# A change to a kernel

A Trainium2 kernel in raw Bass. Each change is traced through the code before it is run; then its result is given, and at the end why.

## The inputs

From the reference program:

~~~python
D_MODEL = 1024
BATCH = 1
SEQ = 256
DEPTH = 2
N_A = DEPTH // 2
N_B = DEPTH - N_A
POOL_WINDOWS = (2, 4, 8, 16)
POOL_GROUPS = len(POOL_WINDOWS)
GC = D_MODEL // POOL_GROUPS
N_HEADS = 16
HEAD_DIM = D_MODEL // N_HEADS
D_FF = 4 * D_MODEL
Q_BLOCK = 128
EPS = 1e-6
DEPTH_2 = 1
D_MIX = D_MODEL
D_CONV = D_MIX // 2
D_ATTN = D_MIX - D_CONV
CONV_WIDTH = 3
CONV_GROUPS = 8
HEAD_DIM_2 = 64
V_DIM = 2 * HEAD_DIM_2
N_HEADS_2 = D_ATTN // V_DIM
Q_WIDTH = N_HEADS_2 * 2 * HEAD_DIM_2
D_IN = 3 * D_CONV + 2 * Q_WIDTH + N_HEADS_2 * V_DIM
N_EXPERT_GROUPS = 4
EXPERTS_PER_GROUP = 8
TOP_K = 2
D_EXPERT = D_MODEL // 2
_drawn_inputs = setup_inputs
def setup_inputs(seed=0):
    out = dict(first_inputs(seed))
    for name, value in second_inputs(seed + 1).items():
        if name != "x":
            out[name + "_2"] = value
    return out
def setup_inputs(seed=0):
    import zlib
    import numpy as np
    out = dict(_drawn_inputs(seed))
    spreads = {}
    factors = {'attn_norm_g_2': 3.504,
     'conv_out_g_2': 12.953,
     'q_norm_g_2': 7.354,
     'k_norm_g_2': 8.0,
     'lambda_q1_2': 6.329,
     'lambda_k1_2': 5.414,
     'lambda_q2_2': 4.479,
     'lambda_k2_2': 8.0,
     'attn_subln_g_2': 8.0,
     'ffn_norm_g_2': 4.293}
    for name, (base, spread) in spreads.items():
        noise = np.random.default_rng([zlib.crc32(name.encode()), seed]).standard_normal(out[name].shape)
        drawn = base * np.exp(spread * noise) if base else spread * noise
        out[name] = __import__('jax').numpy.asarray(drawn.astype(out[name].dtype))
    for name, factor in factors.items():
        out[name] = (out[name] * factor).astype(out[name].dtype)
    return out
~~~

## The kernel

This version passes the check below. Parts that the changes do not touch are left out, as marked.

~~~python
from contextlib import ExitStack
import concourse.bass as bass
import numpy as np
from concourse import mybir
P = 128
D = 1024
T = 256
TT = T // P
KD = D // P
FF = 4096
COLS = 512
EPS = 1e-6
# ... lines 13 to 25 left out
CHUNK = 4096
CPB = 12
ALU = mybir.AluOpType
ACT = mybir.ActivationFunctionType
F32 = mybir.dt.float32
F32R = mybir.dt.float32r
I32 = mybir.dt.int32
AX = mybir.AxisListType
C_IDENT, C_NTRI, C_NONE, C_STRICT, C_CAUSAL, C_BEFORE, C_ONES, C_BLOCK, C_IOTA, C_RANK, C_END = (
    0, 128, 256, 384, 512, 640, 768, 896, 1024, 1056, 1064)
def shape_constants():
    i = np.arange(P)
    row, col = i[:, None], i[None, :]
    c = np.zeros((P, C_END), np.float32)
    c[:, C_IDENT:C_IDENT + P] = row == col
    c[:, C_NTRI:C_NTRI + P] = -1.0 * (row >= col)
    c[:, C_NONE:C_NONE + P] = -1.0
    c[:, C_STRICT:C_STRICT + P] = np.where(row >= col, NEG, 0.0)
    c[:, C_CAUSAL:C_CAUSAL + P] = np.where(col > row, NEG, 0.0)
    c[:, C_BEFORE:C_BEFORE + P] = row < col
    c[:, C_ONES:C_ONES + P] = 1.0
    c[:, C_BLOCK:C_BLOCK + P] = (row // 64 == col // 64) / 64.0
    c[:, C_IOTA:C_IOTA + SLOTS] = np.arange(1, SLOTS + 1)[None, :]
    c[:, C_RANK:C_RANK + NE] = (NE - np.arange(NE))[None, :]
    t = np.arange(T)
    pool = np.zeros((P, len(WINDOWS), TT, T), np.float32)
    for w, win in enumerate(WINDOWS):
        m = ((t[:, None] <= t[None, :]) & (t[:, None] > t[None, :] - win)) / np.minimum(t + 1, win)[None, :]
        m = m - np.eye(T)
        pool[:, w] = m.reshape(TT, P, T).transpose(1, 0, 2)
    return c, np.concatenate([pool[:, :, 0, :P + max(WINDOWS)].reshape(P, -1), pool[:, :, 1, P:].reshape(P, -1)], axis=1)
S_GAINS, S_POOLG, S_QKG, S_CONVW, S_CONVG, S_SUBG, S_LAM, S_ROUTER, SMALL_END = (
    0, 48, 56, 58, 70, 74, 202, 458, 458 + KD * (NG + NG * NE))
def pack_small(a):
    def every(v):
        return np.broadcast_to(v.reshape(1, -1), (P, v.size))
    pieces = [a[n][i].reshape(P, KD) for n, i in (("mlp_pre_g", 0), ("kv_norm_g", slice(None)), ("mix_pre_g", 1), ("mlp_pre_g", 1),
                                                  ("attn_norm_g_2", 0), ("ffn_norm_g_2", 0))]
    pieces.append(a["mix_pre_g"][0].reshape(KD, P).T)
    pieces += [np.tile(a[n][0], 2).reshape(P, 1) for n in ("q_norm_g_2", "k_norm_g_2")]
    pieces += [a["conv_w_2"][0, i].reshape(4, P).T for i in range(3)]
    pieces.append(a["conv_out_g_2"][0].reshape(4, P).T)
    pieces.append(every(a["attn_subln_g_2"][0]))
    pieces += [every(a[n][0]) for n in ("lambda_q1_2", "lambda_k1_2", "lambda_q2_2", "lambda_k2_2")]
    pieces.append(np.concatenate([a["w_router_group_2"][0].reshape(P, KD, NG), a["w_router_expert_2"][0].reshape(P, KD, NG * NE)],
                                 axis=2).reshape(P, -1))
    return np.ascontiguousarray(np.concatenate(pieces, axis=1))
N_POOL = 0
N_MLP = (1, 25)
N_KV = 17
N_WO = 23
N_IN = 41
N_WOUT = 47
N_MOE = 49
ROW_CHUNKS = {N_KV, N_KV + 1, N_WO, N_WO + 1, N_IN, N_IN + 1, N_IN + 2, N_WOUT, N_WOUT + 1}
PAIRS = RING // 2
PAIR_ITERS = FF // COLS // PAIRS
QI = 4 * RING
AHEAD = 2
BAND = P + max(WINDOWS)
HALVES = (1, 3, 4)
EDGE_CHUNKS = (N_KV, N_MLP[1], N_IN)
GATED = 12
OUT = 24
# ... lines 90 to 95 stand in the diff
    if p < OUT:
        return N_IN + 3 + (p - GATED) % 3, (p - GATED) // 3
    return N_WOUT + (p - OUT) // 4, p % 4
def ring_place(m, first):
    return m if first and m < EARLY[0] else m - len(EARLY)
def former(m, first):
    place = ring_place(m, first) - MOE_RING
    return place if first and place < EARLY[0] else place + len(EARLY)
def split_count(n):
    if N_IN + 3 <= n < N_IN + 6:
        return 4 * (N_IN - 1) + GATED + 9 + (n - N_IN - 3) + 1
    return 4 * n
MOE_RING = 2 * RING
MOE_SLOTS = (1, 2, 7, 3, 0, 4, 5, 6)
EARLY = (3, 4)
MOE_UNROLL = 2
MOE_FRONT = [len(range(q, N_MOE, RING)) for q in range(RING)] + [0] * RING
def build(nc, a, out):
    ctx = ExitStack()
    with ctx:
        def sem(name):
            return ctx.enter_context(nc.semaphore(name))
        top = [-(-nc.sbuf_base // 64) * 64]
        def at(name, shape, offset, dt=F32):
            return nc.alloc_sbuf_tensor_at(name, shape, dt, offset=offset)
        def region(nbytes):
            base = top[0]
            top[0] += -(-nbytes // 64) * 64
            return base
        def sb(name, shape, dt=F32):
            return at(name, shape, region(4 * int(np.prod(shape[1:]))), dt)
        K = 1024
        consts = sb("consts", [P, C_END])
        identr = sb("identr", [P, P], F32R)
        strictr = sb("strictr", [P, P], F32R)
        x = sb("x", [P, TT, D])
        h = sb("h", [P, TT, D])
        packed = sb("packed", [P, SMALL_END])
        gains = packed[:, S_GAINS:S_POOLG].rearrange("p (g k) -> p g k", k=KD)
        poolg = packed[:, S_POOLG:S_QKG]
        qkg = packed[:, S_QKG:S_CONVW]
        convw = packed[:, S_CONVW:S_CONVG].rearrange("p (i m) -> p i m", m=4)
        convg = packed[:, S_CONVG:S_SUBG]
        subg = packed[:, S_SUBG:S_LAM]
        lamv = packed[:, S_LAM:S_ROUTER].rearrange("p (i d) -> p i d", d=64)
        wr = packed[:, S_ROUTER:SMALL_END].rearrange("p (k e) -> p k e", k=KD)
        row = sb("row", [P, D])
        qg8 = sb("qg8", [P, 1])
        lam = sb("lam", [P, 8])
        ss = sb("ss", [P, 2])
        ss4 = sb("ss4", [P, 4])
        ms = sb("ms", [P, 2])
        lnv = sb("lnv", [P, 2])
        r0 = sb("r0", [P, 2])
        r1 = sb("r1", [P, 2])
        rstd = sb("rstd", [P, 2])
        rstd2 = sb("rstd2", [P, 2])
        rstd2s = sb("rstd2s", [P, 2])
        rows = sb("rows", [P, T])
        st2 = sb("st2", [P, 2, 8])
        qkst = sb("qkst", [P, 4, 16])
        inv_sum = sb("inv_sum", [P, UNITS])
        sub = sb("sub", [P, 6, 8])
        small = sb("small", [P, 320])
# ... lines 160 to 196 left out
        ps = ctx.enter_context(nc.psum_tensor("ps", [P, 8, COLS], F32))
# ... lines 198 to 210 left out
        before = consts[:, C_BEFORE:C_BEFORE + P]
# ... lines 212 to 234 left out
        a2T = h[:, 1, COLS:D].rearrange("p (b t) -> p b t", b=2)
# ... lines 236 to 239 left out
        S = moe[:, 512:768]
# ... lines 241 to 338 left out
        a2T_done = sem("a2T_done")
        a2T_ready = sem("a2T_ready")
# ... lines 341 to 348 left out
        o2T_ready = sem("o2T_ready")
# ... lines 350 to 540 left out
        def _(pe):
# ... lines 542 to 740 left out
            def project(m, tokens=range(TT)):
                for s in tokens:
                    for half in range(2):
                        last = mm3(acc[:, s, half * COLS:(half + 1) * COLS],
                                   [q[:, m, s * P:(s + 1) * P] for q in (mixT_hi, mixT_lo)],
                                   [q[:, m % 4, half * COLS:(half + 1) * COLS] for q in (w_hi, w_lo)],
                                   m == 0, m == KD - 1)
                if 1 in tokens:
                    last.then_inc(quarters_used, 1)
                elif m == KD - 1:
                    last.then_inc(half_done, 1)
            pe.wait_ge(prob_ready, PAIRED)
            for m in range(4):
# ... lines 754 to 756 left out
                project(m)
            pe.wait_ge(oT_ready, KD)
            for s in range(TT):
                for m in range(4, KD):
                    if s == 0:
                        split(N_WO + 1, m % 4)
                    project(m, [s])
            mlp(1, 2, 6)
            def mean_squares(f):
                pe.wait_ge(sq2_ready, f + 1)
                if f:
                    pe.wait_ge(ms2_ready, f)
                mm(ps[:, 5, 0:T], blockmean, sq2[:, f * T:(f + 1) * T], start=True, stop=True).then_inc(ms2_done, 1)
            def turn_heads(i):
                pe.wait_ge(qk_scaled, i + 1)
                for s in range(TT):
                    for m in range(4):
                        last = nc.tensor.transpose(ps[:, (4, 0)[i] + s, m * P:(m + 1) * P],
                                                   qk_tokens[i][:, s * COLS + m * P:s * COLS + (m + 1) * P], ident)
                    last.then_inc(qk_turned, 1)
            def scores2(u):
                s, hd = u // 4, u % 4
                nk = (s + 1) * P
                if u == 0:
                    pe.wait_ge(qk_ready, 4)
                else:
                    pe.wait_ge(e2_ready, 2 * u)
                for c in range(2):
                    mm(ps[:, c, 0:nk], q2n[64 * c:64 * c + 64, hd, s * P:(s + 1) * P],
                       k2n[64 * c:64 * c + 64, hd, 0:nk], start=True, stop=False)
                for c in range(2):
                    last = mm(ps[:, c, s * P:nk], ident, causal, start=False, stop=True)
                last.then_inc(s2_done, 1)
            def turn2(u):
                s = u // 4
                pe.wait_ge(a2_ready, u + 1)
                if u >= 1:
                    pe.wait_ge(a2T_ready, u)
                for b in range(s + 1):
                    last = nc.tensor.transpose(ps[:, 2, b * P:(b + 1) * P], a2[:, u % 2, b * P:(b + 1) * P], ident)
                last.then_inc(a2T_done, 1)
            def out2(u):
                s, hd = u // 4, u % 4
                if u == 0:
                    pe.wait_ge(v2_ready, 2)
                pe.wait_ge(a2T_ready, u + 1)
                for b in range(s + 1):
                    last = mm(ps[:, 6 + s, hd * VD:(hd + 1) * VD], a2T[:, u % 2, b * P:(b + 1) * P],
                              v2[:, b, hd * VD:(hd + 1) * VD], start=(b == 0), stop=(b == s))
                if hd == 3:
                    last.then_inc(o2_done, 1)
            def turn_output(s):
                pe.wait_ge(o2n_ready, s + 1)
                pe.wait_ge(conv_gated, 4) if s == 0 else pe.wait_ge(ms2_ready, 4)
                for hd in range(4):
                    last = nc.tensor.transpose(ps[:, 4 + s, hd * P:(hd + 1) * P], o2[:, s, hd * VD:(hd + 1) * VD], ident)
                last.then_inc(o2T_done, 1)
            def bank_free(p):
                r, f = (p - 2 - GATED) % 3, (p - 2 - GATED) // 3
                return (xc_ready, cu_ready, conv_gated)[r], f + 1
            keep_busy(7, 11)
            turn_half(h, 0, h_ready, 3, 4)
            keep_busy(7, 8)
            token_half(ps[:, 0, :], 0, 3, N_IN, 4 * (N_IN - 1) + 1)
            turn_half(h, 1, h_ready, 4, 6)
            keep_busy(3, 8)
            token_half(ps[:, 1, :], 1, 3, N_IN, 4 * (N_IN - 1) + 1)
            for p in range(4, OUT + 4):
# ... lines 825 to 831 stand in the diff
                if p < GATED:
                    token_major([ps[:, (2 if p < 8 else 6) + s, :] for s in range(TT)], p % 4)
                elif p < OUT:
                    if p >= GATED + 2:
                        pe.wait_ge(*bank_free(p))
                    channel_major(ps[:, 3 + p % 2, 0:T], p % 4, (hT_hi, hT_lo))
                else:
                    pe.wait_ge(cT_ready, p - OUT + 1)
                    project(p - OUT)
                if p - 2 in UNIT_STEP and p != OUT:
                    out2(UNIT_STEP[p - 2])
                if p - 1 in UNIT_STEP:
# ... lines 844 to 861 stand in the diff
                pe.wait_ge(rT_lo, s + 1)
                pe.wait_ge(rT_hi, s + 1)
                for k in range(KD):
                    last = mm(logits(s), xrT[:, k, s * P:(s + 1) * P], wr[:, k, :], start=(k == 0), stop=(k == KD - 1))
                last.then_inc(lg_done, 1)
            def seed(s, half):
                mm(acc[:, s, half * COLS:(half + 1) * COLS], ident, x[:, s, half * COLS:(half + 1) * COLS], start=True, stop=True)
            seed(0, 0)
            turn_half(x, 1, x_ready, 10, 6)
            router(0)
            router(1)
            seed(0, 1)
            keep_busy(7, 15)
            pe.wait_ge(ind_ready, 1)
            mm(wk(1)[:, 0:32], before, ind[:, 0, :], start=True, stop=True)
            mm(wk(1)[:, 64:96], ones, ind[:, 0, :], start=True, stop=False)
            mm(wk(1)[:, 64:96], before, ind[:, 1, :], start=False, stop=True)
            mm(wk(1)[:, 128:160], ones, ind[:, 0, :], start=True, stop=False)
            mm(wk(1)[:, 128:160], ones, ind[:, 1, :], start=False, stop=True).then_inc(pos_done, 1)
            keep_busy(7, 3)
            pe.wait_ge(h_ready, 6)
            def experts(it, i2, u, first=False, last_pair=False):
                opening, closing = first and u == 0, last_pair and u == MOE_UNROLL - 1
                def chunk(c):
                    data, loaded, loads, place = moe_slot(u * CPB + c, first)
                    pe.wait_ge(loaded, i2 * (16 * loads) + 16 * place)
                    return data
                def gather(pair):
                    for k in (2 * pair, 2 * pair + 1):
                        for s in range(TT):
                            last = mm(slot_tokens(k, opening), h[:, s, k:D:KD], G[:, s, :], start=(s == 0), stop=(s == TT - 1))
                    last.then_inc(xg_done, 1)
                def turn_weights():
                    pe.wait_ge(Gw_ready, it + 1)
                    for s in range(TT):
                        last = nc.tensor.transpose(wk(1)[:, s * P:(s + 1) * P], Gw[:, s, :], ident)
                    last.then_inc(S_done, 1)
                def project_slots(side, ks, w):
                    for k in ks:
                        if opening and k % 2 == 0:
                            w4 = chunk(BATCH * side + k // 2).rearrange("p (j k f) -> p j k f", j=BATCH, k=2)
                        for j in range(BATCH):
                            q = slice(SLOTS * j, SLOTS * (j + 1))
                            last = mm(wk(side)[q, :], xgT[:, k, q], w4[:, j, k % 2, :] if opening else w[j][:, k, :],
                                      start=(k == 0), stop=(k == KD - 1))
                            if j == BATCH - 1 and k % 2 if opening else k == KD - 1:
                                last.then_inc(chunks_used, 1)
                def matrices(side):
                    return [chunk(BATCH * side + j).rearrange("p (k f) -> p k f", k=KD) for j in range(BATCH)]
                pe.wait_ge(G_ready, it + 1)
                if opening:
                    for pair in range(4):
                        gather(pair)
                        if pair < 2:
                            seed(1, pair)
                        elif pair == 3:
                            turn_weights()
                        pe.wait_ge((xg_lo, xg_hi)[pair // 2], pair % 2 + 1)
                        project_slots(0, (2 * pair, 2 * pair + 1), None)
                    pe.wait_ge(S_ready, it + 1)
                    project_slots(1, range(KD), None)
                else:
                    for pair in range(4):
                        gather(pair)
# ... lines 926 to 984 left out
        def _(act):
# ... lines 986 to 1022 left out
            def take_bank(turn, s, b, bank, gain):
                act.wait_ge(hT_banks, 4 * turn + 2 * s + b + 1)
                for k in range(4 * b, 4 * b + 4):
                    last = fn(hT_hi[:, k, s * P:(s + 1) * P], ps[:, bank + b, (k % 4) * P:(k % 4 + 1) * P], ACT.Copy,
# ... lines 1027 to 1031 left out
            def split(n, f, src, i=0, edge=True):
# ... lines 1033 to 1036 left out
                fn(parts(n if edge else None, f)[0].rearrange("p (k w) -> p k w", k=KD), src, ACT.Copy).then_inc(hi_ready, 1)
# ... lines 1038 to 1041 left out
            def ahead_step(p):
                p += AHEAD
                if p < STEPS:
# ... lines 1045 to 1048 left out
                    fn(w_hi[:, p % 4, :].rearrange("p (k w) -> p k w", k=KD), quarter(n, f), ACT.Copy).then_inc(hi_ready, 1)
# ... lines 1050 to 1059 left out
            for k in range(6):
                if k % 2 == 0:
                    act.wait_ge(yT_banks, k // 2 + 1)
                last = fn(yT[:, k, :], wk(k // 2)[:, (k % 2) * T:(k % 2) * T + T], ACT.Copy, scale=poolg[:, k:k + 1])
# ... lines 1064 to 1137 left out
            fn(identr[:, :], ident, ACT.Copy).then_inc(maskr_ready, 1)
            fn(strictr[:, :], strict, ACT.Copy).then_inc(maskr_ready, 1)
# ... lines 1140 to 1143 left out
            def query_upper(k):
                return fn(mixT_hi[:, k, :].rearrange("p (s t) -> p s t", s=TT),
                          ps[:, k // 4:4:2, (k % 4) * P:(k % 4 + 1) * P], ACT.Copy, scale=gains[:, 2, k:k + 1])
            def attend(i):
# ... lines 1148 to 1153 left out
                if i >= 3:
                    m = i - 3
                    act.wait_ge(o_done, m + 1)
                    fn(mixT_hi[:, m, :], wk(2 + m % 2)[:, 0:T], ACT.Copy).then_inc(oT_hi, 1)
# ... lines 1158 to 1164 left out
                    if m >= 2:
                        act.wait_ge(o_done, m - 1)
                    fn(att[:, m % 2, 2, :, :], ps[:, 2 * (m % 3):2 * (m % 3) + 2, 0:384], ACT.Exp).then_inc(prob_ready, 1)
            for t in range(2, 24):
                if t < 6:
                    query_upper(2 * t - 4)
                    last = query_upper(2 * t - 3)
                    if t == 5:
                        last.then_inc(q_hi, 1)
                ahead(N_KV + t // 4, t % 4)
                if t == 6 or t == 9:
                    act.wait_ge(diag_ready, 2)
                    i = t // 9
                    act.wait_ge(quarters_used, 4 * (N_KV + 1 + i))
                    for s in range(TT):
                        fn(v[:, s, i * COLS:(i + 1) * COLS], wk(2 * s + i), ACT.Copy, scale=rstd[:, s:s + 1]).then_inc(v_taken, 1)
                if t == 8:
                    act.wait_ge(rows_done, 1)
                    fn(rows[:, :], ps[:, 3, T:2 * T], ACT.Copy).then_inc(rows_ready, 1)
                if t in (21, 22):
                    attend(t - 21)
            for i in range(2, PAIRED + 3):
                attend(i)
            for n in (N_WO, N_WO + 1):
                for f in range(4 if n == N_WO else 2):
                    ahead(n, f)
            edge_to_next(1, N_WO + 2, N_MLP[1], 2, 3, None)
            mlp(1)
            edge_to_next(2, N_IN, N_IN, 3, 4, rstd2s, 4)
            act.wait_ge(lam_dots, 1)
            fn(lam[:, 2:4], lam[:, 0:2], ACT.Exp).then_inc(lam_exp, 1)
            def part(buf, f):
                return buf[:, f * T:(f + 1) * T]
            def wide_rsqrt(f):
                act.wait_ge(ms2_done, f + 1)
                fn(part(wms, f), ps[:, 5, 0:T], ACT.Copy, bias=EPS).then_inc(ms2_ready, 1)
                act.wait_ge(ms2_ready, f + 1)
                order(fn(part(wr0, f), part(wms, f), ACT.Ln))
                fn(part(wr0, f), part(wr0, f), ACT.Exp, scale=-0.5).then_inc(rw_ready, 1)
            def head_squares(i, s):
                if i == 0 and s == 0:
                    act.wait_ge(half_done, HALVES[2] + 1)
                else:
                    act.wait_ge(quarters_used, 4 * (N_IN + 1 + i))
                if i:
                    act.wait_ge(qk_mean, 1)
                fn(qk_squares[:, s * COLS:(s + 1) * COLS], ps[:, 2 * i + s, :], ACT.Square).then_inc(qk_squared, 1)
            def head_rsqrt(i):
                act.wait_ge(qk_mean, i + 1)
                order(fn(qkst[:, 2, :], qkst[:, 1, :], ACT.Ln))
                fn(qkst[:, 2, :], qkst[:, 2, :], ACT.Exp, scale=-0.5).then_inc(qk_root, 1)
            def heads(i):
                for s in range(TT):
                    act.wait_ge(qk_turned, 2 * i + s + 1)
                    fn((q2n, k2n)[i][:, :, s * P:(s + 1) * P], ps[:, (4, 0)[i] + s, :].rearrange("p (m t) -> p m t", m=4), ACT.Copy,
                       scale=(qg8[:, :], qkg[:, 1:2])[i]).then_inc(qk_ready, 1)
            def conv_squares(f):
                act.wait_ge(conv_gated, f + 1)
                fn(sq2[:, f * T:(f + 1) * T], convy[:, f, :], ACT.Square).then_inc(sq2_ready, 1)
            def output_squares(s):
                act.wait_ge(o2_done, s + 1)
                fn(o2[:, s, :], ps[:, 6 + s, :], ACT.Square).then_inc(o2sq_ready, 1)
            def output_rsqrt(s):
                act.wait_ge(subms_ready, s + 1)
# ... lines 1229 to 1234 stand in the diff
                    act.wait_ge(nm_ready, u + 1)
# ... lines 1236 to 1247 stand in the diff
                if p == 4:
                    head_squares(0, 1)
                if p == 8:
                    head_squares(1, 0)
                    head_squares(1, 1)
                if p >= 2:
                    ahead_step(p)
                if p == 5 or p == 9:
                    head_rsqrt(p // 8)
                if p == 7 or p == 11:
                    heads(p // 8)
                if p == GATED:
                    act.wait_ge(quarters_used, 4 * N_IN + GATED)
                    for s in range(TT):
                        fn(v2[:, s, :], ps[:, 6 + s, :], ACT.Copy).then_inc(v2_ready, 1)
                if GATED < p <= OUT:
                    r, f = (p - 1 - GATED) % 3, (p - 1 - GATED) // 3
                    if r == 0:
                        act.wait_ge(quarters_used, 4 * N_IN + p)
# ... lines 1267 to 1276 stand in the diff
                    output_squares(0)
                if p == OUT:
# ... lines 1279 to 1286 stand in the diff
            for s in range(TT):
                act.wait_ge(x_ready, 9 + s)
                sum_squares(x[:, s, :], s)
                act.wait_ge(hT_banks, 16 + 2 * s + 1)
                fn(xrT[:, 0:4, s * P:(s + 1) * P], wk(2 * s).rearrange("p (k t) -> p k t", k=4), ACT.Copy).then_inc(rT_lo, 1)
            rsqrt()
            act.wait_ge(router_rstd, 1)
            for s in range(TT):
                fn(h[:, s, :], x[:, s, :], ACT.Copy, scale=rstd[:, s:s + 1]).then_inc(h_ready, 1)
            act.wait_ge(gd_ready, 1)
            fn(small[:, 16:24], small[:, 8:16], ACT.Exp).then_inc(ge_ready, 1)
            act.wait_ge(dd_ready, 1)
            fn(small[:, 26:28], small[:, 24:26], ACT.Exp).then_inc(de_ready, 1)
            def experts(it, opening=False):
                for k in range(4):
                    if k % 2 == 0:
                        act.wait_ge(xg_done, it * 4 + (k // 2 + 1 if opening else 2))
                    last = fn(xgT[:, k, :], slot_tokens(k, opening), ACT.Copy, scale=gains[:, 5, k:k + 1])
                    if k % 2:
                        last.then_inc(xg_lo, 1)
                act.wait_ge(S_done, it + 1)
                fn(S, wk(1)[:, 0:T], ACT.Copy).then_inc(S_ready, 1)
                act.wait_ge(chunks_used, it * CPB + (4))
                fn(act_r, wk(0), ACT.Exp, scale=-1.0).then_inc(ex_ready, 1)
                act.wait_ge(actT_done, it + 1)
                fn(actT.rearrange("p f c -> p (f c)"), wk(1), ACT.Copy).then_inc(actT_ready, 1)
                act.wait_ge(y_half, it + 1)
                fn(ysb[:, 0:COLS], wk(2), ACT.Copy).then_inc(y_lo, 1)
            experts(0, True)
            act.wait_ge(most_ready, 1)
            n_most = act.value_load(most[0:1, 0:1], min_val=0, max_val=T)
            with act.Fori(1, GROUPS) as g:
                experts(g)
            def leave(half):
                c = slice(half * COLS, (half + 1) * COLS)
                fn(outsb[:, 0, c], acc[:, 0, c], ACT.Copy).then_inc(out_lo, 1)
            for half in range(2):
                act.wait_ge(moe_done, 2 * half + 1)
                leave(half)
            with act.If(n_most > SLOTS):
                with act.Fori(1, PASSES) as b:
                    with act.Fori(0, GROUPS) as g:
                        experts(b * GROUPS + g)
                act.wait_ge(moe_done, 2 * TT + 1)
                act.wait_ge(stored, 64)
                for half in range(2):
                    leave(half)
        @block.vector
        def _(dve):
            order = Order(dve, dve_order)
            ve = nc.vector
            turns = [0]
            def rsqrt():
                i = turns[0]
                dve.wait_ge(ss_ready, 2 * i + 2)
                ve.tensor_scalar(ms[:, :], ss[:, :], 1.0 / D, EPS, ALU.mult, ALU.add).then_inc(ms_ready, 1)
                dve.wait_ge(r0_ready, i + 1)
                order(ve.tensor_tensor(r1[:, :], r0[:, :], r0[:, :], ALU.mult))
                order(ve.scalar_tensor_tensor(r1[:, :], r1[:, :], -0.5, ms[:, :], ALU.mult, ALU.mult))
                order(ve.scalar_tensor_tensor(rstd[:, :], r1[:, :], 1.5, r0[:, :], ALU.add, ALU.mult))
                turns[0] += 1
            def post_half(edge, chunks, s, scaled2):
                dve.wait_ge(row_loaded, 16 * (edge + 1))
                if s == 0:
                    dve.wait_ge(half_done, HALVES[edge])
# ... lines 1352 to 1585 left out
            def wide_rsqrt(f):
                dve.wait_ge(ms2_ready, f + 1)
                dve.wait_ge(rw_ready, f + 1)
                e, r, m = part(wr0, f), part(wr1, f), part(wms, f)
                order(ve.tensor_tensor(r, e, e, ALU.mult))
                order(ve.scalar_tensor_tensor(r, r, -0.5, m, ALU.mult, ALU.mult))
                order(ve.scalar_tensor_tensor(r, r, 1.5, e, ALU.add, ALU.mult))
# ... lines 1593 to 1606 left out
                                            ps[:, 2 * i + s, :].rearrange("p (m d) -> p m d", m=8), r, ALU.mult)
                last.then_inc(qk_scaled, 1)
            def conv_input(f, p):
                dve.wait_ge(xc_ready, f + 1)
                dve.wait_ge(quarters_used, 4 * N_IN + p)
                ve.tensor_tensor(convu[:, f, 2:], ps[:, 3 + (p - 1) % 2, 0:T], xc[:, f, :], ALU.mult).then_inc(cu_ready, 1)
                dve.wait_ge(cu_ready, f + 1)
                order(ve.tensor_scalar(convy[:, f, :], convu[:, f, 2:2 + T], convw[:, 2, f:f + 1], None, ALU.mult))
                for tap in (1, 0):
                    order(ve.scalar_tensor_tensor(convy[:, f, :], convu[:, f, tap:tap + T], convw[:, tap, f:f + 1], convy[:, f, :],
                                                  ALU.mult, ALU.add))
            def conv_gate(f, p):
                dve.wait_ge(quarters_used, 4 * N_IN + p)
                ve.tensor_tensor(convy[:, f, :], ps[:, 3 + (p - 1) % 2, 0:T], convy[:, f, :], ALU.mult).then_inc(conv_gated, 1)
            def conv_normed(f):
                wide_rsqrt(f)
                ve.scalar_tensor_tensor(convy[:, f, :], convy[:, f, :], convg[:, f:f + 1], part(wr1, f), ALU.mult, ALU.mult)\
                  .then_inc(n2_ready, 1)
            def output_mean_squares(s):
                q = slice(4 * s, 4 * s + 4)
                dve.wait_ge(o2sq_ready, s + 1)
                order(ve.tensor_tensor(sub[:, 3, q], inv_sum[:, q], inv_sum[:, q], ALU.mult))
                order(ve.tensor_reduce(sub[:, 0, q], o2[:, s, :].rearrange("p (m d) -> p m d", m=4), AX.X, ALU.add))
                order(ve.tensor_tensor(sub[:, 0, q], sub[:, 0, q], sub[:, 3, q], ALU.mult))
                ve.tensor_scalar(sub[:, 1, q], sub[:, 0, q], 1.0 / VD, EPS, ALU.mult, ALU.add).then_inc(subms_ready, 1)
            def output_normed(s):
                q = slice(4 * s, 4 * s + 4)
                dve.wait_ge(subr_ready, s + 1)
                order(ve.tensor_tensor(sub[:, 4, q], sub[:, 3, q], sub[:, 3, q], ALU.mult))
                order(ve.scalar_tensor_tensor(sub[:, 4, q], sub[:, 4, q], -0.5, sub[:, 1, q], ALU.mult, ALU.mult))
                order(ve.scalar_tensor_tensor(sub[:, 5, q], sub[:, 4, q], 1.5, sub[:, 3, q], ALU.add, ALU.mult))
                order(ve.tensor_tensor(sub[:, 5, q], sub[:, 5, q], inv_sum[:, q], ALU.mult))
                for m in range(4):
                    last = ve.scalar_tensor_tensor(o2[:, s, m * VD:(m + 1) * VD], ps[:, 6 + s, m * VD:(m + 1) * VD],
                                                   sub[:, 5, 4 * s + m:4 * s + m + 1], subg[:, :], ALU.mult, ALU.mult)
                last.then_inc(o2n_ready, 1)
            for p in range(STEPS):
                if p in UNIT_STEP:
                    u = UNIT_STEP[p]
                    dve.wait_ge(s2_done, u + 1)
                    ve.tensor_reduce(st2[:, u % 2, 0:2], ps[:, 0:2, 0:(u // 4 + 1) * P], AX.X, ALU.max,
                                     negate=True).then_inc(nm_ready, 1)
                if GATED < p <= OUT and (p - GATED) % 3 == 0:
                    conv_gate((p - GATED) // 3 - 1, p)
                if p >= 2:
                    ahead_step(p)
                if p == 2:
                    head_sums(0, 0)
                if p == 4:
                    head_sums(0, 1)
                    ve.memset(convu[:, :, 0:2], 0.0)
                if p == 8:
                    head_sums(1, 0)
                    head_sums(1, 1)
                if p == 5 or p == 9:
                    head_scales(p // 8)
                if GATED < p <= OUT and (p - GATED) % 3 == 2:
                    conv_input((p - GATED) // 3, p)
                if p in UNIT_STEP:
                    u = UNIT_STEP[p]
                    b, nk = u % 2, (u // 4 + 1) * P
                    dve.wait_ge(e2_ready, 2 * u + 2)
                    order(ve.reciprocal(st2[:, b, 4:5], st2[:, b, 3:4]))
                    order(ve.scalar_tensor_tensor(st2[:, b, 6:7], st2[:, b, 4:5], lam[:, 5:6], st2[:, b, 2:3], ALU.mult, ALU.mult))
# ... lines 1671 to 1693 stand in the diff
            for s in range(TT):
                if s == 0:
                    dve.wait_ge(half_done, HALVES[2] + 2)
                else:
                    dve.wait_ge(quarters_used, 4 * N_MOE)
                ve.tensor_tensor(x[:, s, :], x[:, s, :], acc[:, s, :], ALU.add).then_inc(x_ready, 1)
                dve.wait_ge(hT_banks, 16 + 2 * s + 2)
                ve.tensor_copy(xrT[:, 4:8, s * P:(s + 1) * P], wk(2 * s + 1).rearrange("p (k t) -> p k t", k=4)).then_inc(rT_hi, 1)
            i = turns[0]
            dve.wait_ge(ss_ready, 2 * i + 2)
            ve.tensor_scalar(ms[:, :], ss[:, :], 1.0 / D, EPS, ALU.mult, ALU.add).then_inc(ms_ready, 1)
            dve.wait_ge(r0_ready, i + 1)
            order(ve.tensor_tensor(r1[:, :], r0[:, :], r0[:, :], ALU.mult))
            order(ve.scalar_tensor_tensor(r1[:, :], r1[:, :], -0.5, ms[:, :], ALU.mult, ALU.mult))
            ve.scalar_tensor_tensor(rstd[:, :], r1[:, :], 1.5, r0[:, :], ALU.add, ALU.mult).then_inc(router_rstd, 1)
            dve.wait_ge(router_rstd, 1)
            def piece(c, n, *shape):
                ap = small[:, c:c + n]
                if len(shape) == 2:
                    return ap.rearrange("p (a b) -> p a b", a=shape[0])
                if len(shape) == 3:
                    return ap.rearrange("p (a b c) -> p a b c", a=shape[0], b=shape[1])
                return ap
            def over(ap, n):
                return ap.unsqueeze(2).to_broadcast([P, ap.shape[1], n])
            LG = piece(64, 72, TT, 36)
            for s in range(TT):
                dve.wait_ge(lg_done, s + 1)
                order(ve.tensor_scalar(LG[:, s, :], logits(s), rstd[:, s:s + 1], None, ALU.mult))
            lgg = LG[:, :, 0:NG]
            gmax, gsum, ggate, gr = piece(0, 2), piece(2, 2), piece(4, 2), piece(6, 2)
            gd, ge = piece(8, 8, TT, NG), piece(16, 8, TT, NG)
            dd, de, w1, w2 = piece(24, 2), piece(26, 2), piece(28, 2), piece(30, 2)
            m1, m2, rr = piece(32, 2), piece(34, 2), piece(36, 2)
            goh = piece(40, 8, TT, NG)
            sel, oh1, oh2, t8, cw, o12 = (piece(140 + 16 * i, 16, TT, NE) for i in range(6))
            prod = piece(256, 64, TT, NG, NE)
            order(ve.tensor_reduce(gmax, lgg, AX.X, ALU.max))
            def first_max(dst, src, top, n):
                order(ve.tensor_tensor(dst, src, over(top, n), ALU.is_ge))
                r = rank[:, NE - n:NE].unsqueeze(1).to_broadcast([P, TT, n])
                order(ve.tensor_tensor(dst, dst, r, ALU.mult))
                order(ve.tensor_reduce(rr, dst, AX.X, ALU.max))
                order(ve.tensor_tensor(dst, dst, over(rr, n), ALU.is_equal))
            first_max(goh, lgg, gmax, NG)
            gohb = goh.unsqueeze(3).to_broadcast([P, TT, NG, NE])
            order(ve.tensor_tensor(prod, LG[:, :, NG:].rearrange("p s (g e) -> p s g e", g=NG), gohb, ALU.mult))
            order(ve.tensor_reduce(sel, prod.rearrange("p s g e -> p s e g"), AX.X, ALU.add))
            order(ve.tensor_reduce(m1, sel, AX.X, ALU.max))
            first_max(oh1, sel, m1, NE)
            order(ve.scalar_tensor_tensor(t8, oh1, NEG, sel, ALU.mult, ALU.add))
            order(ve.tensor_reduce(m2, t8, AX.X, ALU.max))
            first_max(oh2, t8, m2, NE)
            order(ve.tensor_tensor(o12, oh1, oh2, ALU.add))
            ve.tensor_tensor(ind[:, :, :].rearrange("p s (g e) -> p s g e", g=NG), gohb,
                             o12.unsqueeze(2).to_broadcast([P, TT, NG, NE]), ALU.mult).then_inc(ind_ready, 1)
            ve.tensor_tensor(gd, lgg, over(gmax, NG), ALU.subtract).then_inc(gd_ready, 1)
            ve.tensor_tensor(dd, m2, m1, ALU.subtract).then_inc(dd_ready, 1)
            dve.wait_ge(ind_ready, 1)
            dve.wait_ge(pos_done, 1)
            pos = wk(1)[:, 0:128].rearrange("p (s e) -> p s e", s=TT)[:, :, 0:NG * NE]
            order(ve.scalar_tensor_tensor(posm[:, :, :], pos, 1.0, ind[:, :, :], ALU.add, ALU.mult))
            def weights():
                order(ve.tensor_reduce(mostf[:, :], wk(1)[:, 128:160], AX.X, ALU.max))
# ... lines 1758 to 1838 left out
~~~

## The check

Each version is built for the chip and then run in the instruction-level simulator with its race detector on. The run must end, and the outputs must be finite and agree with the reference within bounds. A version can fail by a data race, a semaphore race, a deadlock, NaN or inf, wrong values, a read of memory that it has not written, or a refusal by the build. The simulator fills memory that was never written with NaN and refuses most reads of bytes that still belong to an earlier tile. The race detector takes semaphore waits and drains, with what follows from them, as order. Queue order serves between TensorE's matmuls and transposes, except in the row-tile case below; on another engine it does not order a compute instruction's write after an earlier compute instruction's read, whatever the distance. It also counts as data races, when nothing orders them, two engines on one PSUM bank and 32-partition quadrant, reads included; two matmuls from different row tiles of one tiling mode into one bank and quadrant; and two Pool instructions in which different Q7 cores both read or both write the same 16 partitions, the cores being counted from each operand's start partition. A wait on an engine's compute instruction covers its earlier compute instructions. Most reads of SBUF or PSUM bytes last written under another tensor's name are refused, padding included.

## Change 1, to the kernel above

~~~diff
--- before.py
+++ after.py
@@ -90,6 +90,7 @@
 STEPS = 32
 UNITS = TT * HEADS2
 UNIT_STEP = {GATED + 3 * (u // 2) + u % 2: u for u in range(UNITS)}
+MEAN_STEP = {min(GATED + 3 * f + 5, OUT + 1): f for f in range(4)}
 def step_quarter(p):
     if p < GATED:
         return N_IN + p // 4, p % 4
@@ -825,7 +826,6 @@
                 if p in UNIT_STEP:
                     scores2(UNIT_STEP[p])
                 if p == OUT:
-                    out2(UNITS - 1)
                     pe.wait_ge(cu_ready, 4)
                 if p >= 4:
                     pe.wait_ge(lo_ready, 4 * (N_IN - 1) + p + 1)
@@ -844,18 +844,21 @@
                     turn2(UNIT_STEP[p - 1])
                 if p == 6 or p == 10:
                     turn_heads(p // 8)
-                if GATED < p <= OUT and p % 3 == 0:
-                    mean_squares((p - GATED) // 3 - 1)
+                if GATED + 3 < p < OUT and p % 3 == 1:
+                    mean_squares((p - GATED - 1) // 3 - 1)
+                if p == OUT:
+                    mean_squares(3)
+                    out2(UNITS - 1)
                 if p == OUT + 1:
                     turn_output(0)
-                if p == OUT + 2:
-                    turn_output(1)
-            pe.wait_ge(o2T_ready, 2)
             for s in range(TT):
+                pe.wait_ge(o2T_ready, s + 1)
                 for m in range(4, KD):
                     if s == 0:
                         pe.wait_ge(lo_ready, 4 * (N_IN - 1) + OUT + m + 1)
                     project(m, [s])
+                    if s == 0 and m == 5:
+                        turn_output(1)
                     if s == 1 and m == 5:
                         turn_half(x, 0, x_ready, 9, 4)
             def router(s):
@@ -1229,6 +1232,11 @@
                 order(fn(sub[:, 2, 4 * s:4 * s + 4], sub[:, 1, 4 * s:4 * s + 4], ACT.Ln))
                 fn(sub[:, 3, 4 * s:4 * s + 4], sub[:, 2, 4 * s:4 * s + 4], ACT.Exp, scale=-0.5).then_inc(subr_ready, 1)
             for p in range(STEPS):
+                if p - 2 in UNIT_STEP:
+                    u = UNIT_STEP[p - 2]
+                    nk = (u // 4 + 1) * P
+                    act.wait_ge(a2T_done, u + 1)
+                    fn(a2T[:, u % 2, 0:nk], ps[:, 2, 0:nk], ACT.Copy).then_inc(a2T_ready, 1)
                 if p in UNIT_STEP:
                     u = UNIT_STEP[p]
                     nk = (u // 4 + 1) * P
@@ -1236,12 +1244,7 @@
                     for c in range(2):
                         fn(e2[:, u % 2, c, 0:nk], ps[:, c, 0:nk], ACT.Exp, bias=st2[:, u % 2, c:c + 1],
                            accum_out=st2[:, u % 2, 2 + c:3 + c]).then_inc(e2_ready, 1)
-                if p - 2 in UNIT_STEP:
-                    u = UNIT_STEP[p - 2]
-                    nk = (u // 4 + 1) * P
-                    act.wait_ge(a2T_done, u + 1)
-                    fn(a2T[:, u % 2, 0:nk], ps[:, 2, 0:nk], ACT.Copy).then_inc(a2T_ready, 1)
-                if p == OUT + 1:
+                if p == OUT + 2:
                     output_rsqrt(1)
                 if p == 2:
                     head_squares(0, 0)
@@ -1267,10 +1270,10 @@
                         fn(xc[:, f, :], ps[:, 3 + (p - 1) % 2, 0:T], ACT.Copy).then_inc(xc_ready, 1)
                     elif r == 2:
                         conv_squares(f)
-                if GATED + 4 <= p <= OUT + 1 and (p - GATED) % 3 == 1:
-                    wide_rsqrt((p - GATED - 4) // 3)
-                if GATED + 5 <= p <= OUT + 2 and (p - GATED) % 3 == 2:
-                    f = (p - GATED - 5) // 3
+                if p in MEAN_STEP:
+                    wide_rsqrt(MEAN_STEP[p])
+                if p - 1 in MEAN_STEP:
+                    f = MEAN_STEP[p - 1]
                     act.wait_ge(n2_ready, f + 1)
                     fn(mixT_hi[:, f, :], convy[:, f, :], ACT.Copy).then_inc(cT_hi, 1)
                 if p == GATED + 8:
@@ -1279,8 +1282,8 @@
                     output_squares(1)
                 if p == GATED + 10:
                     output_rsqrt(0)
-                if p == OUT + 2 or p == OUT + 3:
-                    s = p - OUT - 2
+                if p == OUT + 2 or p == OUT + 5:
+                    s = (p - OUT) // 5
                     act.wait_ge(o2T_done, s + 1)
                     fn(mixT_hi[:, 4:8, s * P:(s + 1) * P], ps[:, 4 + s, :].rearrange("p (m t) -> p m t", m=4), ACT.Copy)\
                         .then_inc(o2T_hi, 1)
@@ -1671,23 +1674,23 @@
                     order(ve.reciprocal(inv_sum[:, u:u + 1], st2[:, b, 2:3]))
                     ve.scalar_tensor_tensor(a2[:, b, 0:nk], e2[:, b, 1, 0:nk], st2[:, b, 6:7], e2[:, b, 0, 0:nk],
                                             ALU.mult, ALU.add).then_inc(a2_ready, 1)
-                if GATED + 4 <= p <= OUT + 1 and (p - GATED) % 3 == 1:
-                    conv_normed((p - GATED - 4) // 3)
-                if GATED + 5 <= p <= OUT + 2 and (p - GATED) % 3 == 2:
-                    f = (p - GATED - 5) // 3
+                if p in MEAN_STEP:
+                    conv_normed(MEAN_STEP[p])
+                if p - 1 in MEAN_STEP:
+                    f = MEAN_STEP[p - 1]
                     dve.wait_ge(cT_hi, f + 1)
                     ve.tensor_tensor(mixT_lo[:, f, :], convy[:, f, :], mixT_hi[:, f, :].bitcast(F32), ALU.subtract)\
                       .then_inc(cT_ready, 1)
                 if p == GATED + 9:
                     output_mean_squares(0)
+                if p == OUT + 1:
+                    output_mean_squares(1)
                 if p == OUT:
-                    output_mean_squares(1)
-                if p == GATED + 11:
                     output_normed(0)
-                if p == OUT + 1:
+                if p == OUT + 3:
                     output_normed(1)
-                if p == OUT + 2 or p == OUT + 3:
-                    s = p - OUT - 2
+                if p == OUT + 2 or p == OUT + 5:
+                    s = (p - OUT) // 5
                     dve.wait_ge(o2T_hi, s + 1)
                     ve.tensor_tensor(mixT_lo[:, 4:8, s * P:(s + 1) * P], ps[:, 4 + s, :].rearrange("p (m t) -> p m t", m=4),
                                      mixT_hi[:, 4:8, s * P:(s + 1) * P].bitcast(F32), ALU.subtract).then_inc(o2T_ready, 1)
~~~

### Trace

1. Hunks in order.
 - `MEAN_STEP` is new: f to min(12+3f+5, 25), giving 17, 20, 23, 25.
 - PE, p == OUT: `out2(UNITS - 1)` leaves the head of step 24. It touches a2T, v2, bank 7, and waits on a2T_ready.
 - PE: mean_squares moves to p = 16, 19, 22, 24 (bank 5, sq2_ready, ms2_ready, ms2_done); out2(7) goes to the tail of step 24; turn_output(1) moves behind m == 5 of token half 0; the o2T_ready wait is split per half.
 - ACT: the bank 2 to a2T copy moves to the head of the step; output_rsqrt(1) moves to 26; wide_rsqrt and the mixT_hi copy follow MEAN_STEP; the o2T copies run at 26 and 29.
 - DVE: conv_normed and mixT_lo follow MEAN_STEP; output_mean_squares(1) at 25, output_normed(0) at 24, output_normed(1) at 27; o2T lows at 26 and 29.

2. UNIT_STEP by hand: u0..u7 sit at 12, 13, 15, 16, 18, 19, 21, 22. PE runs scores2 at that step, turn2 one later, out2 two later. ACT copies a2T at p-2, so u=0 at 14, u=3 at 18, u=7 at 24. MEAN_STEP[p] on both ACT and DVE names the same f at the same step.

3. Does the moved a2T copy block ACT? At p=15 ACT first waits `a2T_done` 2. PE gives it in turn2(1) at step 14, which needs a2_ready 2 (DVE step 13) and a2T_ready 1 (ACT step 14). None of these needs ACT's step 15 exponentials, so there is no cycle. Slot reuse: the copy for u=7 overwrites slot 1, last read by out2(5) at PE step 21. turn2(7) is issued at step 23, matmuls complete in program order on TensorE as the Trainium skill's TensorE page states, and a2T_done 8 covers that read.

4. Do the moved mean squares meet their partners? f=0: conv_squares(0) at ACT 15, mean_squares(0) at PE 16 ((16-13)//3-1 = 0), wide_rsqrt(0) at ACT 17, mixT_hi at 18. f=2: PE 22, ACT 23 and 24. f=3: at PE 24 it waits sq2_ready 4 (ACT 24, after conv_gated 4 from DVE 24) and ms2_ready 3 (ACT 23). ACT 25 takes ms2_done 4. cT_ready 4 comes at DVE 26, and PE needs it at p=27. Every chain closes.

5. Does ACT hang at step 24 on o2_done 2? output_squares(1) waits for out2(7), now behind mean_squares(3). That needs conv_squares(3), which stands earlier in ACT's step 24, and a2T_ready 8, given at the head of it. No hang follows.

6. The tail: subms_ready 2 comes at DVE 25, after conv_normed(3), which needs rw_ready 4 from ACT 25. output_rsqrt(1) at ACT 26 gives subr_ready 2, output_normed(1) at DVE 27 gives o2n_ready 2, and PE's turn_output(1) follows. turn_output(0) at PE 25 needs o2n_ready 1 (DVE 24). The o2T copies at (26-24)//5 = 0 and (29-24)//5 = 1 use the right half and fall within 32 steps. PE half 0 needs only o2T_ready 1, so PE reaches turn_output(1) before it asks for o2T_ready 2. The lo_ready values for quarters 30 and 31 come from ahead_step(28) and ahead_step(29). ahead_step(29) precedes the step 29 o2T block on both engines. Liveness holds.

7. Banks of that tail: turn_output(0) writes bank 4, last read by conv_gate(3) at 3+(23 % 2) = 4, and `pe.wait_ge(conv_gated, 4)` closes it. turn_output(1) writes bank 5, last read by ACT's wms copy, closed by ms2_ready 4. turn_half(x, 0, ...) into banks 4 and 5 stands after o2T_ready 2.

8. Now the removed out2(7). Its waits were `pe.wait_ge(a2T_ready, u + 1)` with u=7, so a2T_ready 8 was met before step 24's `project(p - OUT)`. What does project(0) write? `acc[:, s, half * COLS:(half + 1) * COLS]`, four banks. acc's definition is left out, but its place follows. ACT reads `wk(2 * s)` after turn_half with first bank 4 and then 6, so wk(i) is bank 4+i. During the projections banks 4 and 5 take turn_output and 6 and 7 hold o2, which output_normed still reads. Of 8 banks, acc can only be 0 to 3. project(0) therefore overwrites banks 0 to 3, bank 2 among them.

9. Who still uses banks 0, 1 and 3? Banks 0 and 1: ACT's exponentials and DVE's max for u=7. turn2(7) at PE 23 waits a2_ready 8, and DVE's a2 follows `dve.wait_ge(e2_ready, 2 * u + 2)` = 16, so both are closed. Bank 3: conv_input(3) at p=23 reads 3+(22 % 2) = 3, closed by `pe.wait_ge(cu_ready, 4)`.

10. Who still uses bank 2? turn2(7) writes `ps[:, 2, 0:256]` at the end of PE step 23. ACT reads it at its step 24: `fn(a2T[:, u % 2, 0:nk], ps[:, 2, 0:nk], ACT.Copy).then_inc(a2T_ready, 1)`, u=7, nk=256. Between turn2(7) and project(0) the PE waits are:
 - cu_ready 4: from DVE step 23, behind xc_ready 4 from ACT step 22;
 - lo_ready 4*40+25: quarter 24, prepared by ahead_step(22), two steps earlier on both engines;
 - cT_ready 1: DVE step 18, behind ACT step 18.
None covers an ACT instruction of step 24. Some lines of ahead_step are left out, but its printed `p += AHEAD` fixes the step. a2T_ready 8 is now awaited only in out2(7), after project(0).

11. Could another order arise? a2T_done only holds ACT behind turn2(7), not PE behind ACT. TensorE writes bank 2 for acc[:, 1, 0:512] after the bank 0 and 1 matmuls, while ACT may still be in step 23's work or in the copy. Same bank, all quadrants, two engines: the Trainium skill's PSUM page says such an overlap is a collision that corrupts reads and that the hardware does not arbitrate. If the copy comes late it would read projection sums as attention weights, giving wrong values as well. The race is there on any schedule, because nothing orders the pair.

12. Weighing: liveness, bank 4 and 5 reuse and a2T slot reuse all close. The one fault is the lost a2T_ready 8 before project(0), a PE write of bank 2 against ACT's read. The detector counts it whether or not the values suffer. The forecast is a data race on PSUM bank 2 at step 24.

Verdict before the run: it fails with a data race (chance of passing: 4 in 100).

### Result

The version failed with a data race.

~~~text
PsumBankConflict: PSUM bank conflict (core 0): Activation READ(ps) and the earlier PE WRITE(ps) both use PSUM bank 2, partitions 0-31, and nothing orders them: the earlier instruction is PE instruction #3722 and engine Activation is only synchronized with PE instructions through #3713.
Prior Instruction I-3699 :  PE Matmult out=[dt.float32@ps_set+1024:[[4096, 128], [1, 512]]] in=[dt.float32r@w_hi_79_set:[[4096, 128], [1, 512]], dt.float32r@mixT_lo_82_set+128:[[2048, 128], [1, 128]]] start_tensor_calc=False stop_tensor_calc=False tile_size=(128, 128) tile_position=(0, 0) 
Current Instruction I-6122 : ACT Activation wait:S[a2T_done]>=8 out=[dt.float32@h_53_set+1792:[[2048, 128], [1, 256]]] in=[dt.float32@ps_set+1024:[[4096, 128], [1, 256]], 0, 1, 0] func=ActivationFunctionType.Copy  update:S[a2T_ready]++1
~~~

## Trying a fix

Step 10 found this fault. `ps_set+1024` is bank 2; with `mixT_lo_82_set+128`, the PE write #3722 belongs to token half 1 of `project(0)`. The Activation read into `a2T` is synchronized only through #3713. Step 24 needs `a2T_ready` at 8 before `project(0)`, without moving `out2(7)`.

~~~diff
--- before.py
+++ after.py
@@ -827,4 +827,5 @@
                     scores2(UNIT_STEP[p])
                 if p == OUT:
+                    pe.wait_ge(a2T_ready, UNITS)
                     pe.wait_ge(cu_ready, 4)
                 if p >= 4:
~~~

The wait puts the bank 2 copy for u=7 before every matmul of `project(0)`. It cannot close a cycle: ACT raises `a2T_ready` to 8 at the head of its step 24, after `turn2(7)` of PE step 23, and its step 23 needs only `ms2_done` 3 from PE step 22. The later wait in `out2(7)` is then already met. The remaining risk is a fault in the reshuffled tail or in left-out lines that the first report hid. Chance of passing: 90 in 100.

The patched version failed with a data race.

~~~text
RaceCondition: Single-core race (core 0)
WRITE(early_slot0_105) without proper synchronization with prior op READ(vbuf_89) which is PE instruction #3727, but this WRITE is only synchronized with PE instructions through #3725. The current op is SDMA packets on HWDGE queue of SP (qSPDynamicHW) engines 0,1,2,3,4,5,6,7,8,9,10,11,12,13,14,15 (#60 on engine 0).
Prior Instruction I-3708 :  PE Matmult wait:S[a2T_ready]>=8 out=[dt.float32@ps_set+3968:[[4096, 128], [1, 128]]] in=[dt.float32@vbuf_89_set+384:[[2048, 128], [1, 128]], dt.float32@h_53_set+1792:[[2048, 128], [1, 128]]] start_tensor_calc=True stop_tensor_calc=False tile_size=(128, 128) tile_position=(0, 0) 
[cut]
~~~

### A second try, on top of the first

The bank 2 race is gone, and a second fault from the same move shows; the message is cut. `turn2(7)` ends at #3713 and `project(0)` has twelve matmuls, so #3725 is its last, which raises `quarters_used`. `mean_squares(3)` is #3726, and #3727 is the first matmul of `out2(7)`, reading `vbuf_89` at head 3. The SP load into `early_slot0_105` shares its bytes; its wait is left out, but likely counts that `quarters_used`. Formerly `out2(7)` stood before `project(0)`, so the increment covered it. A repair must put the `v2` reads before that increment. The SP wait is not printed, so the moved `out2` line goes back to the head; its own `a2T_ready` wait replaces the first try's.

~~~diff
--- before.py
+++ after.py
@@ -827,5 +827,5 @@
                     scores2(UNIT_STEP[p])
                 if p == OUT:
-                    pe.wait_ge(a2T_ready, UNITS)
+                    out2(UNITS - 1)
                     pe.wait_ge(cu_ready, 4)
                 if p >= 4:
@@ -850,5 +850,4 @@
                 if p == OUT:
                     mean_squares(3)
-                    out2(UNITS - 1)
                 if p == OUT + 1:
                     turn_output(0)
~~~

With `out2(7)` first, its reads of `v2` end by #3725's increment, and its `a2T_ready` wait of 8 still guards bank 2. `mean_squares(3)` already followed `project(0)` before the change. No cycle arises, since the same wait stood there in the first try. The risk left is another early load over a buffer that now has later readers, such as `o2` in `turn_output(1)`, which moved behind m == 5 of token half 0. Left-out lines decide that. Chance of passing: 80 in 100.

The patched version passed the check.

The run shows that `out2(7)` ahead of `project(0)` is enough; the patched version was not run on a chip. It cures both faults with real order, giving up the later place of `out2(UNITS - 1)`; the other moves stay. The first try's "without moving `out2(7)`" holds for bank 2 alone: the second run refused that order because of `v2`. Its "needs only `ms2_done` 3" is false: ACT's step 23 also waits for `a2T_done` 7, from PE step 22 as well, and part of `ahead_step` is left out. The second try's `quarters_used` wait and count of twelve matmuls rest on left-out lines. Its "must" is too strict: a longer SP wait, not tried, could also order the load after the `v2` reads.

## Why change 1 failed

A PE write into a PSUM bank and 32-partition quadrant needs to be ordered, as by a wait, after the other engine's last read of it. In the passing kernel `a2T_ready`, asked for inside `out2(UNITS - 1)` at the head of step 24, protected bank 2 as a side effect.

The same place protected `v2`. A count raised by a matmul covers that matmul and the PE instructions before it, so a load released by `project(0)` needs the last `v2` read ahead of that increment. A wait for bank 2 alone did not supply this.

A chip would be exposed too: by the Trainium skill's PSUM page, overlapping accesses collide and readers mostly get wrong data, and a late copy would read projection sums. Not run.

The trace in hindsight. The forecast was right, with the right pair. Steps 8 and 10 decided it: the wait lost with `out2(UNITS - 1)`, then the list of PE's remaining waits. Step 12 is false where it says "The one fault": the second run showed the load over `v2`. Step 1 lists `v2` among what the moved call touches, but no step asks what overwrites it next.

Step 8 placed `acc` in banks 0 to 3 by elimination, its definition being left out; the first message confirms bank 2. Step 10 relied on the step of `ahead_step(22)`, whose body is partly left out; the message agrees that no such order exists. The liveness and bank 4 and 5 findings of steps 3 to 7 are not contradicted: the patched version passed in the simulator. It keeps those moves, except that `out2(UNITS - 1)` comes before `project(0)` again and `mean_squares(3)` after it, so step 5's order of the two was not itself run to the end.

To carry over. When a consumer is moved later on the TensorE queue, list the waits inside it and check whether any instruction now ahead of it relied on one of them, as a matmul does that writes a PSUM bank whose reader the wait covered. Then list what it reads and writes, and check whether a semaphore increment now ahead of it lets another engine or a DMA overwrite what it reads, or use what it writes, too early.
